# A change to a kernel

A Trainium2 kernel in raw Bass. Each change is traced through the code before it is run; then its result is given, and at the end why.

## The inputs

From the reference program:

~~~python
D_MODEL = 1024
BATCH = 1
SEQ = 256
DEPTH = 2
DEC_BATCH = 8
DEC_SEQ = 8
PAST_LEN = 2048
PAGE_SIZE = 128
GLA_HEADS = 4
GLA_DK = D_MODEL // 16
GLA_DV = D_MODEL // 8
GLA_LOWRANK = 16
GLA_TAU = 16.0
RET_HEADS = 4
RET_DK = D_MODEL // 16
RET_DV = D_MODEL // 8
ROPE_BASE = 10000.0
MIX_CHUNK = 32
XA_HEADS = 4
XA_DH = D_MODEL // 8
MEM_LEN = 256
D_FF = ((8 * D_MODEL // 3 + 255) // 256) * 256
CONV_W = 3
NORM_EPS = 1e-6
N_BRANCH = 3
SPLIT_SIZES = (GLA_HEADS * GLA_DK, GLA_HEADS * GLA_DK, GLA_HEADS * GLA_DV, GLA_HEADS * GLA_DV, GLA_LOWRANK,
               RET_HEADS * RET_DK, RET_HEADS * RET_DK, RET_HEADS * RET_DV, RET_HEADS * RET_DV,
               XA_HEADS * XA_DH, N_BRANCH * D_MODEL)
IN_COLS = sum(SPLIT_SIZES)
kernel_name = 'gla_retnet_memxattn_convffn_step'
~~~

The reference program's inputs, by name, type and shape:

~~~text
x_prompt: float32 [1, 256, 1024]
x_sample: float32 [8, 8, 1024]
mem_prompt: float32 [1, 256, 1024]
state_gla: float32 [2, 8, 4, 64, 128]
state_ret: float32 [2, 8, 4, 64, 128]
state_ffn_conv: float32 [2, 8, 2, 2816]
cache_mem_k: float32 [2, 8, 256, 4, 128]
cache_mem_v: float32 [2, 8, 256, 4, 128]
norm1_g: float32 [2, 1024]
w_in: float32 [2, 1024, 6672]
gla_a_up: float32 [2, 16, 256]
gla_a_b: float32 [2, 256]
gla_onorm_g: float32 [2, 512]
ret_gnorm_g: float32 [2, 512]
mem_norm_g: float32 [2, 1024]
w_mem_kv: float32 [2, 1024, 1024]
w_br_gla: float32 [2, 512, 1024]
w_br_ret: float32 [2, 512, 1024]
w_br_xa: float32 [2, 512, 1024]
b_gate: float32 [2, 3072]
w_out: float32 [2, 1024, 1024]
norm2_g: float32 [2, 1024]
w_up: float32 [2, 1024, 5632]
conv_w: float32 [2, 3, 2816]
conv_b: float32 [2, 2816]
w_down: float32 [2, 2816, 1024]
final_g: float32 [1024]
~~~

## The kernel

This version passes the check below. Parts that the changes do not touch are left out, as marked.

~~~python
import math
from contextlib import ExitStack
import concourse.bass as bass
import numpy as np
from concourse import mybir
D_MODEL, SEQ, DEPTH, DEC_BATCH, DEC_SEQ, PAST = 1024, 256, 2, 8, 8, 2048
HEADS, DK, DV, LOWRANK, CHUNK, MEM = 4, 64, 128, 16, 32, 256
D_FF, CONV_W, ROPE_BASE = 2816, 3, 10000.0
P = 128
KT_ = D_MODEL // P
NS = DEC_BATCH * DEC_SEQ
T = SEQ + NS
NCH = SEQ // CHUNK
# ... lines 14 to 16 left out
UW = 8 * P
XSCALE = float(DV) ** -0.5
U_PAR, U_MK, U_MV, U_GA, U_XQ, U_QK, U_GV, U_RV, U_SIL, U_GATE = 0, 1, 5, 9, 10, 14, 22, 26, 30, 38
U_BR, U_OUT, U_UP1, U_DN1, U_UP2, U_DN2, UNITS = 62, 74, 82, 106, 118, 138, 148
C_N1, C_N2, C_MN, C_BG, C_CW, C_CB, C_AB, C_ON, C_GN, C_AU = 0, 8, 16, 24, 48, 114, 136, 138, 142, 146
C_CS = C_AU + 256
NPAR = C_CS + FT * 16
K_ID, K_ONE, K_CEN, K_PERM, K_MASK, K_COS, K_SIN = 0, 128, 256, 384, 512, 832, 1152
K_DQ, K_DK, K_RST, K_DE, K_BM, K_CM, NCON = 1472, 2112, 2752, 3072, 3076, 3084, 3088
def build_trunk(nc, w, x_in, mem_in, cache_k, cache_v, st_in, consts, final_g,
                y_out, pst_out, sst_out, conv_out, mk_out, mv_out):
    f32, f32r, u32 = mybir.dt.float32, mybir.dt.float32r, mybir.dt.uint32
# ... lines 29 to 31 left out
    with ctx:
        def sb(name, shape, dt=f32):
            return ctx.enter_context(nc.sbuf_tensor(name, shape, dt))
        def sem(name):
            return ctx.enter_context(nc.semaphore(name))
        raw = sb("raw", [P, 4, UW])
        whi = sb("whi", [P, 4, UW], f32r)
        wlo = sb("wlo", [P, 2, UW], f32r)
        x = sb("x", [P, KT_, T])
        hh = sb("hh", [P, KT_, T], f32r)
        hl = sb("hl", [P, KT_, T], f32r)
        oh = sb("oh", [P, 12, T], f32r)
        ol = sb("ol", [P, 12, T], f32r)
        par = sb("par", [P, NPAR])
        con = sb("con", [P, NCON])
# ... lines 47 to 57 stand in the diff
            free[0] += n
            assert free[0] <= ARENA, free[0]
            return free[0] - n
        def at(o, *dims):
            n = math.prod(dims)
            v = arena[:, o:o + n]
            if len(dims) == 2:
                v = v.rearrange("p (a b) -> p a b", a=dims[0])
            if len(dims) == 3:
                v = v.rearrange("p (a b c) -> p a b c", a=dims[0], b=dims[1])
            return v
        o_qk = ar(8 * T)
        qd, kd = at(o_qk, 4, T), at(o_qk + 4 * T, 4, T)
        o_v = ar(6 * 512)
        vt = at(o_v, 2, 3, 512)
        memraw = at(o_v, KT_, MEM)
        o_sil = ar(8 * T)
        sil = at(o_sil, 8, T)
        o_ke = ar(4 * T)
        ke = at(o_ke, 4, T)
        o_kt = ar(4 * 3 * P)
        kT = at(o_kt, 4, 3, P)
        o_gn = ar(4 * T)
        o_g = ar(24 * T)
        G = at(o_g, 24, T)
        o_s = ar(4736 + 1024)
        S = at(o_s, NCH, P)
# ... lines 85 to 91 stand in the diff
        pT = at(o_g + 8448, 2, 2, MEM)
        sS = at(o_g + 9472, 512)
        zsb, tmpa, ln1 = at(o_sil, 2, T), at(o_sil + 2 * T, 2, T), at(o_sil + 4 * T, 2, T)
# ... lines 95 to 101 stand in the diff
        AP_ = 258 + 80
        apad = [at(o_g + i * 340, 340) for i in range(2)]
        cc = [[at(o_g + 700 + (3 * i + k) * 340, 340) for k in range(3)] for i in range(2)]
        gg = [at(o_g + 2800 + i * 340, 340) for i in range(2)]
        ff = at(o_g + 3500, 2, T)
        ident, ones, cent, perm = (con[:, k:k + P] for k in (K_ID, K_ONE, K_CEN, K_PERM))
        pb = [ctx.enter_context(nc.psum_tensor(f"bank{i}", [P, 512], f32)) for i in range(8)]
        A, C, B = pb[0:2], pb[2:4], pb[4:8]
        loaded = [sem(f"unit_loaded{i}") for i in range(4)]
        hi_ready, lo_ready, unit_done = sem("hi_ready"), sem("lo_ready"), sem("unit_done")
        x_in_s, con_s, mem_s, fg_s = sem("x_loaded"), sem("consts_loaded"), sem("mem_loaded"), sem("final_g_loaded")
        cache_s = [sem(f"cache_loaded{i}") for i in range(4)]
        st_s = [sem(f"state_loaded{i}") for i in range(2)]
        out_s = {n: sem(f"stored_{n}") for n in ("mk", "mv", "pst", "sst0", "sst1", "conv", "y")}
        sq_ready, sq_used = sem("square_ready"), sem("square_summed")
        rs_ready, hf_ready, hh_ready, hl_ready = sem("rms_ready"), sem("normed_ready"), sem("normed_hi_ready"), sem("normed_lo_ready")
        mf_ready, mh_ready, ml_ready = sem("mem_normed"), sem("mem_hi_ready"), sem("mem_lo_ready")
        evac = sem("scalar_evacuated")
        memv_ready = sem("memv_ready")
        xscore, xmax, xexp, xp_ready = sem("xscores_done"), sem("xmax_ready"), sem("xexp_ready"), sem("xprobs_ready")
        xpt, xpt_ready, xo_done, xoh, xol = sem("xprobs_turned"), sem("xprobsT_ready"), sem("xout_done"), sem("xout_hi"), sem("xout_lo")
        xk_used, xv_used, xst = sem("cache_k_used"), sem("cache_v_used"), sem("sample_scoresT_ready")
        z_done, ln_ready, b_ready, eb_ready = sem("z_done"), sem("ln_ready"), sem("cumsum_ready"), sem("decays_ready")
        rot_done, rot_used, ke_ready, qd_ready = sem("rot_done"), sem("rot_used"), sem("kend_ready"), sem("qdkd_ready")
        v_ready, kt_done, kt_ready, ktm_ready, ktc_ready = (sem(n) for n in ("v_ready", "kendT_done", "kendT_ready", "kendT_of_batches", "kendT_of_chunks"))
        up_done, sc_done, scm_ready, s_ready = sem("chunk_updates_done"), sem("scores_done"), sem("scores_masked"), sem("states_ready")
        o_done, us_done, snew = sem("o_done"), sem("sample_updates_done"), sem("sample_states_new")
        osb_ready, xc_done, gsq_ready, gss_done, gsr_ready = sem("o_copied"), sem("o_centred"), sem("o_squared"), sem("o_square_summed"), sem("o_rms_ready")
        of_ready, ohr, olr = sem("o_final"), sem("o_hi_ready"), sem("o_lo_ready")
        sig_ready, sil_ready = sem("sigmoid_ready"), sem("silu_ready")
        br_used, mg_ready, mgh, mgl = sem("branch_products_used"), sem("merged_ready"), sem("merged_hi"), sem("merged_lo")
        x_ready = sem("x_updated")
# ... lines 134 to 139 stand in the diff
        block = ctx.enter_context(nc.Block())
        @block.sync
        def _(sp):
            sp.dma_start(con[:, :], consts).then_inc(con_s, 16)
# ... lines 144 to 155 left out
        def _(pool):
# ... lines 157 to 161 left out
            with pool.Fori(0, DEPTH) as l:
                pool.wait_ge(hi_ready, l * UNITS + 1)
                pool.sem_inc(lo_ready, 1)
# ... lines 165 to 173 left out
        def _(act):
            l = [0]
            def link(ins):
                act_n[0] += 1
                ins.then_inc(act_c, 1)
                return ins
# ... lines 180 to 210 left out
            with act.Fori(0, DEPTH) as lv:
# ... lines 212 to 249 left out
                def xexp_(e):
# ... lines 251 to 254 left out
                    for a in range(2):
                        i = nc.scalar.activation(pp[:, e % 2, a, :], bank[:, a * MEM:(a + 1) * MEM], ACT.Exp,
                                                 bias=sml[:, 4 * e + 2 + a:4 * e + 3 + a], scale=XSCALE,
# ... lines 258 to 331 left out
                act.wait_ge(xk_used, lv * 8 + 8)
                nc.scalar.activation(sS, C[1][:, :], ACT.Copy).then_inc(xst, 1)
# ... lines 334 to 337 left out
                for u in (U_GV + 2, U_GV + 3):
                    done(u)
                    if u == U_RV - 1:
                        for a in range(3):
                            nc.scalar.activation(vt[:, 0, a, :], B[a][:, :], ACT.Copy).then_inc(v_ready, 1)
                    hi(u + 4)
                xturn(4)
                for u in range(U_RV, U_SIL):
                    done(u)
                    if u == U_SIL - 1:
                        for a in range(3):
                            nc.scalar.activation(vt[:, 1, a, :], B[a][:, :], ACT.Copy).then_inc(v_ready, 1)
# ... lines 350 to 356 left out
                act.wait_ge(xol, lv * 5 + 5)
                for p in range(2):
                    act.dma_start(s0[:, p], st_in[lv, p]).then_inc(st_s[p], 16)
                for p in range(4):
                    act.wait_ge(kt_done, lv * 4 + p + 1)
                    nc.scalar.activation(kT[:, p].rearrange("p a b -> p (a b)"), B[p][:, 0:3 * P], ACT.Copy).then_inc(kt_ready, 1)
                def gated(u):
                    done(u)
                    if u < U_GATE:
                        i = u - U_SIL
                        nc.scalar.activation(sil[:, i, :], A[u % 2][:, 0:T], ACT.Sigmoid).then_inc(sig_ready, 1)
                    else:
                        j = u - U_GATE
                        nc.scalar.activation(G[:, j, :], A[u % 2][:, 0:T], ACT.Sigmoid,
                                             bias=par[:, C_BG + j:C_BG + j + 1]).then_inc(evac, 1)
                    hi(u + 4)
                for p in range(4):
# ... lines 374 to 405 stand in the diff
                        act.wait_ge(out_s[f"sst{p}"], lv * 32 + 16)
                        act.dma_start(s0[:, p], st_in[lv, p + 2]).then_inc(st_s[p], 16)
                for mp in range(4):
                    for b in range(3):
# ... lines 410 to 412 left out
                    for mm in range(2):
                        m = 2 * mp + mm
                        act.wait_ge(mg_ready, lv * 8 + m + 1)
                        nc.scalar.activation(hh[:, m, :], mf[:, m, :], ACT.Copy).then_inc(mgh, 1)
# ... lines 417 to 423 left out
                for j in range(KT_):
                    act.wait_ge(hf_ready, lv * 16 + 8 + j + 1)
                    nc.scalar.activation(hh[:, j, :], hf[:, j, :], ACT.Copy).then_inc(hh_ready, 1)
                def up_pair(j, s, k, banks, u, iv):
# ... lines 428 to 437 left out
                    nc.scalar.activation(cout[:, k, 2:18].rearrange("p (b t) -> p b t", b=8), ps[:, :, 6:8], ACT.Copy).then_inc(a_ready, 1)
                def ups(u0, n, j0, banks):
                    with act.Fori(0, n // 2) as i:
                        for s in range(2):
# ... lines 442 to 449 left out
                            nc.scalar.activation(oh[:, i * 2 + s, :], ff[:, s, :], ACT.Copy).then_inc(fh_ready, 1)
# ... lines 451 to 477 left out
            act.dma_start(y_out, hf).then_inc(out_s["y"], 16)
            act.wait_ge(out_s["y"], 16)
        @block.vector
        def _(dve):
            l = [0]
            V = nc.vector
            def link(ins):
                dve_n[0] += 1
                ins.then_inc(dve_c, 1)
                dve.wait_ge(dve_c, l[0] * DVE_PER + dve_n[0])
            V.memset(zp[:, 0:1], EPS).then_inc(prol, 1)
            V.memset(zp[:, 1:2], GEPS).then_inc(prol, 1)
            dve.wait_ge(rs_ready, 1)
            V.reciprocal(rmem[:, :], rs[:, 0:MEM]).then_inc(prol, 1)
# ... lines 492 to 503 stand in the diff
                        dve.wait_ge(hh_ready, hv + j + 1)
                        V.tensor_tensor(out=hl[:, j, :], in0=hf[:, j, :], in1=hh[:, j, :].bitcast(f32),
                                        op=ALU.subtract).then_inc(hl_ready, 1)
            with dve.Fori(0, DEPTH) as lv:
# ... lines 508 to 510 left out
                for j in range(KT_):
                    V.scalar_tensor_tensor(out=memraw[:, j, :], in0=memraw[:, j, :], scalar=par[:, C_MN + j:C_MN + j + 1],
                                           in1=rmem[:, :], op0=ALU.mult, op1=ALU.mult).then_inc(mf_ready, 1)
# ... lines 514 to 518 left out
                def xmaxes(e):
# ... lines 520 to 523 left out
                    V.tensor_scalar(sml[:, 4 * e + 2:4 * e + 4], sml[:, 4 * e:4 * e + 2], -XSCALE, None, ALU.mult).then_inc(xmax, 1)
# ... lines 525 to 533 left out
                def xlo(e):
# ... lines 535 to 539 left out
                    V.tensor_tensor(out=o, in0=i0, in1=i1.bitcast(f32), op=ALU.subtract).then_inc(xol, 1)
# ... lines 541 to 558 left out
                for p in range(2):
                    dve.wait_ge(eb_ready, lv * 2 + p + 1)
                    dve.wait_ge(evac, lv * EVACS + 13)
                    V.tensor_tensor(out=ke[:, p, :], in0=kd[:, p, :], in1=ee[:, p, :], op=ALU.mult).then_inc(ke_ready, 1)
# ... lines 563 to 566 left out
                    V.scalar_tensor_tensor(out=qd[:, p, :], in0=qd[:, p, :], scalar=float(DK) ** -0.5, in1=eb[:, p, :],
                                           op0=ALU.mult, op1=ALU.mult).then_inc(qd_ready, 1)
# ... lines 569 to 572 left out
                def rope(r):
                    p, buf = 2 + r % 2, kd if r < 2 else qd
                    if r == 3:
                        dve.wait_ge(qd_ready, lv * 4 + 3)
# ... lines 577 to 579 left out
                    V.tensor_tensor(out=rt[:, 0, :], in0=C[0][:, 0:T], in1=con[:, K_SIN:K_SIN + T], op=ALU.mult).then_inc(rot_used, 1)
# ... lines 581 to 584 left out
                    if r >= 2:
                        i.then_inc(qd_ready, 1)
# ... lines 587 to 589 left out
                    V.tensor_scalar(ke[:, p, SEQ:T], kd[:, p, SEQ:T], con[:, K_DE + 2 * (p - 2) + 1:K_DE + 2 * (p - 2) + 2], None,
                                    ALU.mult).then_inc(ke_ready, 1)
# ... lines 592 to 595 left out
                xmaxes(4)
                xnorm(4)
                rope(2)
                rope(3)
# ... lines 600 to 627 stand in the diff
                    for c in range(NCH):
                        upd = B[c // 4][:, (c % 4) * P:(c % 4) * P + P]
                        if p < 2:
                            dec = sml[:, 40 + 8 * p + c:41 + 8 * p + c]
                        else:
                            dec = con[:, K_DE + 2 * (p - 2):K_DE + 2 * (p - 2) + 1]
                        if c == 0:
                            i = V.tensor_copy(S[:, 0, :], upd)
                        else:
                            i = V.scalar_tensor_tensor(out=S[:, c, :], in0=S[:, c - 1, :], scalar=dec, in1=upd, op0=ALU.mult, op1=ALU.add)
                        if c < NCH - 1:
# ... lines 639 to 646 stand in the diff
                        upd = B[2 + b // 4][:, (b % 4) * P:(b % 4) * P + P]
                        dec = zdec[:, p, b:b + 1] if p < 2 else con[:, K_DE + 2 * (p - 2) + 1:K_DE + 2 * (p - 2) + 2]
                        i = V.scalar_tensor_tensor(out=s0[:, p % 2, b, :], in0=s0[:, p % 2, b, :], scalar=dec, in1=upd, op0=ALU.mult, op1=ALU.add)
                        if b < 7:
                            link(i)
# ... lines 652 to 672 stand in the diff
                for mp in range(4):
                    for b in range(3):
                        dve.wait_ge(unit_done, lv * UNITS + U_BR + 3 * mp + b + 1)
                        for mm in range(2):
                            m = 2 * mp + mm
                            V.tensor_tensor(out=(acc if b == 0 else mt)[:, mm, :], in0=BR[b][mm][:, 0:T], in1=G[:, 8 * b + m, :],
                                            op=ALU.mult).then_inc(br_used, 1)
# ... lines 680 to 692 left out
                for m in range(KT_):
                    dve.wait_ge(unit_done, lv * UNITS + U_OUT + m + 1)
                    V.tensor_tensor(out=x[:, m, :], in0=x[:, m, :], in1=A[m % 2][:, 0:T], op=ALU.add).then_inc(x_ready, 1)
# ... lines 696 to 698 left out
                def ups(j0, n, banks, u0):
                    base = dve_n[0]
                    dve.sem_inc(carrier, 1)
                    with dve.Fori(0, n // 2) as i:
# ... lines 703 to 705 left out
                        for s in range(2):
# ... lines 707 to 712 left out
                            V.scalar_tensor_tensor(out=cc[s][2][:, 0:336], in0=apad[s][:, 2:338], scalar=cw(2), in1=cc[s][1][:, 0:336],
                                                   op0=ALU.mult, op1=ALU.add).then_inc(c_ready, 1)
# ... lines 715 to 742 left out
        def _(pe):
            l = [0]
            MM = nc.tensor.matmul
# ... lines 746 to 748 left out
            def three(out, s, c, n, xh, xl, first, last, flip=False):
                wh, wl = whi[:, s % 4, c:c + n], wlo[:, s % 2, c:c + n]
                prods = ((wh, xh), (wh, xl), (wl, xh))
                for i, (a, b) in enumerate(prods):
                    if flip:
                        a, b = b, a
                    r = MM(out, a, b, start=first and i == 0, stop=last and i == 2, skip_group_check=True)
                return r
            def wait_bank(u):
# ... lines 758 to 761 left out
                elif U_XQ <= u < U_GV:
                    pe.wait_ge(evac, l[0] * EVACS + (u - U_GA) + 3)
                elif U_SIL <= u < U_SIL + 2:
                    pe.wait_ge(evac, l[0] * EVACS + 17)
                elif U_SIL + 2 <= u < U_GATE + 2:
                    pe.wait_ge(sil_ready, l[0] * 8 + u - U_SIL - 1)
                elif U_GATE + 2 <= u < U_BR:
                    pe.wait_ge(evac, l[0] * EVACS + 17 + u - U_GATE - 1)
                elif U_OUT <= u < U_OUT + 2:
# ... lines 771 to 790 stand in the diff
                MM(bank[:, 0:width], ones, sq[:, j % 2, 0:width], start=j == 0, stop=j == KT_ - 1).then_inc(sq_used, 1)
            pe.wait_ge(con_s, 16)
            for j in range(KT_):
                sumsq(j, j + 1, B[0], MEM)
            for j in range(KT_):
                sumsq(j, 8 + j + 1, A[0])
            with pe.Fori(0, DEPTH) as lv:
                l[0] = lv
                pe.wait_ge(hi_ready, lv * UNITS + 1)
                pe.sem_inc(unit_done, 1)
# ... lines 801 to 810 left out
                for e in range(4):
                    for a in range(2):
                        r = MM(B[e][:, a * MEM:(a + 1) * MEM], xq[:, e, a * P:(a + 1) * P], memK[:, e, :], start=True, stop=True,
                               skip_group_check=True)
                    r.then_inc(xscore, 1)
                def turn(e):
                    pe.wait_ge(xp_ready, lv * 5 + e + 1)
                    bank = B[e] if e < 4 else C[1]
                    for m in range(2):
                        for a in range(2):
                            r = nc.tensor.transpose(bank[:, m * MEM + a * P:m * MEM + (a + 1) * P], pp[:, e % 2, a, m * P:(m + 1) * P], ident)
                    r.then_inc(xpt, 1)
                def pv(e):
                    pe.wait_ge(xpt_ready, lv * 5 + e + 1)
# ... lines 825 to 849 stand in the diff
                    if r:
                        pe.wait_ge(rot_used, lv * 4 + r)
                    else:
                        pe.wait_ge(b_ready, lv * 2 + 1)
                    MM(C[0][:, 0:T], perm, buf, start=True, stop=True).then_inc(rot_done, 1)
                unit(U_QK, hh, hl, T)
                unit(U_QK + 1, hh, hl, T)
                for p in range(2):
                    MM(C[p][:, 0:T], par[0:LOWRANK, C_AU + p * P:C_AU + (p + 1) * P], tmpa[0:LOWRANK, 0, :], start=True, stop=True).then_inc(z_done, 1)
                unit(U_QK + 2, hh, hl, T)
# ... lines 860 to 885 stand in the diff
                vunit(U_GV, 0, hh, hl, toks, B)
                pe.wait_ge(xst, lv + 1)
                for a in range(2):
                    for m in range(2):
                        r = nc.tensor.transpose(C[1][:, a * MEM + m * P:a * MEM + (m + 1) * P], sS[:, m * 256 + a * P:m * 256 + (a + 1) * P], ident)
                r.then_inc(xscore, 1)
                vunit(U_GV + 1, 1, hh, hl, toks, B)
                vunit(U_GV + 2, 2, hh, hl, toks, B)
                rot(2)
                turn(4)
                vunit(U_GV + 3, 3, hh, hl, toks, B)
# ... lines 897 to 914 stand in the diff
                    pe.wait_ge(ke_ready, lv * 4 + p + 1)
# ... lines 916 to 983 stand in the diff
                BR = [A, C, B]
                pe.wait_ge(evac, lv * EVACS + 41)
                pe.wait_ge(olr, lv * 8 + 8)
# ... lines 987 to 1001 left out
                def ups(u0, n, j0, banks):
                    pe.sem_inc(carrier, 1)
# ... lines 1004 to 1012 left out
                def downs(u0, n, j0, banks, sums):
                    u = u0
                    for q in range(2):
                        for i in range(n // 2):
# ... lines 1017 to 1026 left out
                            if sums and q == 1 and i < 4:
                                if i == 0:
                                    pe.wait_ge(x_ready, lv * 24 + 20)
                                sumsq(i, lv * 16 + 24 + i + 1, A[0])
                pe.wait_ge(hl_ready, lv * 16 + 16)
                AC = [A[0], A[1], C[0], C[1]]
                ups(U_UP1, FA, 0, AC)
                downs(U_DN1, FA, 0, [B, AC], False)
                pe.wait_ge(x_ready, lv * 24 + 12)
                ups(U_UP2, FB, FA, B)
                pe.wait_ge(x_ready, lv * 24 + 16)
                downs(U_DN2, FB, FA, [AC, B], True)
# ... lines 1039 to 1045 stand in the diff
    c[:, K_ID:K_ID + P] = np.eye(P)
    c[:, K_ONE:K_ONE + P] = 1.0
    c[:, K_CEN:K_CEN + P] = np.eye(P) - 1.0 / P
    for m in range(P):
# ... lines 1050 to 1078 left out
def stream(i, a):
# ... lines 1080 to 1082 left out
    at = np.cumsum([0] + sizes)
    col = {n: w_in[:, at[j]:at[j + 1]] for j, n in enumerate(names)}
    par = np.zeros((P, UW), np.float32)
# ... lines 1086 to 1095 left out
    parts = [par[None], tiles(w_mem[:, :512]), rows(w_mem[:, 512:]), tiles(ga), tiles(col["xq"]), tiles(col["gk"]), tiles(col["gq"]),
             tiles(col["rk"]), tiles(col["rq"]), rows(col["gv"]), rows(col["rv"]), tiles(col["gr"]), tiles(col["rg"]), tiles(col["gates"])]
# ... lines 1098 to 1101 left out
    for t0, n in ((0, FA), (FA, FB)):
# ... lines 1103 to 1141 left out
~~~

## The check

Each version is built for the chip and then run in the instruction-level simulator with its race detector on. The run must end, and the outputs must be finite and agree with the reference within bounds. A version can fail by a data race, a semaphore race, a deadlock, NaN or inf, wrong values, a read of memory that it has not written, or a refusal by the build. The simulator fills memory that was never written with NaN and refuses most reads of bytes that still belong to an earlier tile.

## Change 1, to the kernel above

~~~diff
--- before.py
+++ after.py
@@ -47,11 +47,11 @@
         fg = sb("fg", [P, KT_])
         rmem = sb("rmem", [P, MEM])
         rs = sb("rs", [P, T])
-        rstd = sb("rstd", [P, T])
         cout = sb("cout", [P, FT, 18])
         sml = sb("sml", [P, 64])
         zp = sb("zp", [P, 2])
         zdec = sb("zdec", [P, 2, 8])
+        qz = sb("qz", [P, 2, T])
         arena = sb("arena", [P, ARENA])
         free = [0]
         def ar(n):
@@ -85,7 +85,7 @@
         s0 = at(o_s + 1024, 2, 8, P)
         kTm = at(o_s + 3072, 8, P)
         kTc = at(o_s + 4736, NCH, P)
-        scm = at(o_s + 4096, 2, T)
+        scm = at(o_s + 4096, 2 * T)
         memK, memV, xq = at(o_g, 4, MEM), at(o_g + 1024, 2, 512), at(o_g + 2048, 4, T)
         cache = at(o_g + 3328, 4, 1024)
         pp = at(o_g + 7424, 2, 2, MEM)
@@ -95,7 +95,11 @@
         bcum, eb = at(o_sil + 6 * T, 2, T), at(o_gn, 2, T)
         enb, ee = at(o_sil + 2 * T, 2, T), at(o_sil + 4 * T, 2, T)
         rt = at(o_gn + 2 * T, 2, T)
-        osb, gsq, gri, of_ = at(o_gn, 2, T), at(o_gn + 2 * T, 2, T), at(o_ke, 2, T), at(o_ke + 2 * T, 2, T)
+        osb, gsq, gri, of_ = at(o_gn, 2 * T), at(o_gn + 2 * T, 2 * T), at(o_ke, 2 * T), at(o_ke + 2 * T, 2 * T)
+        PART = (slice(0, 2 * SEQ), slice(2 * SEQ, 2 * T))
+        TOK = (slice(0, SEQ), slice(SEQ, T))
+        def heads(v):
+            return v.rearrange("p (e t) -> p e t", e=2)
         sq, hf = at(o_gn, 2, T), at(o_qk, 8, T)
         acc, mt = at(o_ke, 2, T), at(o_kt, 2, T)
         mf = at(o_qk, 8, T)
@@ -134,6 +138,7 @@
         a_ready, c_ready, g_ready, f_ready, fh_ready, fl_ready = (sem(n) for n in ("a_padded", "conv_ready", "gelu_ready", "ff_ready", "ff_hi", "ff_lo"))
         act_c, dve_c = sem("scalar_chain"), sem("vector_chain")
         prol = sem("prologue_done")
+        qz_ready, qz_zero = sem("padded_queries_ready"), sem("queries_padded_with_zeros")
         carrier = sem("wait_carrier")
         ACT_PER, DVE_PER = PER["act"], PER["dve"]
         act_n, dve_n = [0], [0]
@@ -374,32 +379,32 @@
                     u = U_SIL + 8 * p
                     gated(u)
                     gated(u + 1)
-                    gated(u + 2)
-                    gated(u + 3)
                     act.wait_ge(s_ready, lv * 4 + p + 1)
                     act.dma_start(pst_out[lv, p], S[:, NCH - 1, :]).then_inc(out_s["pst"], 16)
+                    gated(u + 2)
+                    if p >= 2:
+                        act.wait_ge(o_done, lv * 4 + p + 1)
+                        for j in range(2):
+                            nc.scalar.activation(osb[:, PART[j]], C[j][:, 0:2 * (SEQ, NS)[j]], ACT.Copy).then_inc(osb_ready, 1)
+                    gated(u + 3)
+                    if p < 2:
+                        act.wait_ge(o_done, lv * 4 + p + 1)
+                    else:
+                        act.wait_ge(xc_done, lv * 2 + p - 1)
+                    for j in range(2):
+                        nc.scalar.activation(gsq[:, PART[j]], C[j][:, 0:2 * (SEQ, NS)[j]], ACT.Square).then_inc(gsq_ready, 1)
+                    gated(u + 4)
                     act.wait_ge(snew, lv * 4 + p + 1)
                     act.dma_start(sst_out[lv, p], s0[:, p % 2]).then_inc(out_s[f"sst{p % 2}"], 16)
-                    if p >= 2:
-                        for e in range(2):
-                            act.wait_ge(o_done, lv * 8 + 2 * p + e + 1)
-                            nc.scalar.activation(osb[:, e, :], C[e][:, 0:T], ACT.Copy).then_inc(osb_ready, 1)
-                    gated(u + 4)
-                    for e in range(2):
-                        if p < 2:
-                            act.wait_ge(o_done, lv * 8 + 2 * p + e + 1)
-                        else:
-                            act.wait_ge(xc_done, lv * 4 + 2 * (p - 2) + e + 1)
-                        nc.scalar.activation(gsq[:, e, :], C[e][:, 0:T], ACT.Square).then_inc(gsq_ready, 1)
+                    act.wait_ge(gss_done, lv * 4 + p + 1)
+                    for j in range(2):
+                        nc.scalar.activation(gri[:, PART[j]], B[2 + j][:, 0:2 * (SEQ, NS)[j]], ACT.Sqrt, scale=1.0 / DV,
+                                             bias=zp[:, 0:1] if p < 2 else zp[:, 1:2]).then_inc(gsr_ready, 1)
                     gated(u + 5)
-                    for e in range(2):
-                        act.wait_ge(gss_done, lv * 8 + 2 * p + e + 1)
-                        nc.scalar.activation(gri[:, e, :], B[2 + e][:, 0:T], ACT.Sqrt, scale=1.0 / DV,
-                                             bias=zp[:, 0:1] if p < 2 else zp[:, 1:2]).then_inc(gsr_ready, 1)
                     gated(u + 6)
-                    for e in range(2):
-                        act.wait_ge(of_ready, lv * 8 + 2 * p + e + 1)
-                        nc.scalar.activation(oh[:, 2 * p + e, :], of_[:, e, :], ACT.Copy).then_inc(ohr, 1)
+                    for j in range(2):
+                        act.wait_ge(of_ready, lv * 8 + 2 * p + j + 1)
+                        nc.scalar.activation(oh[:, 2 * p:2 * p + 2, TOK[j]], heads(of_[:, PART[j]]), ACT.Copy).then_inc(ohr, 1)
                     gated(u + 7)
                     act.wait_ge(out_s["pst"], lv * 64 + p * 16 + 16)
                     if p < 2:
@@ -492,12 +497,14 @@
             dve.wait_ge(prol, 3)
             dve.wait_ge(con_s, 16)
             dve.wait_ge(fg_s, 16)
+            for e in range(2):
+                V.memset(qz[64 - 64 * e:128 - 64 * e, e, :], 0.0).then_inc(qz_zero, 1)
             dve.sem_inc(f_ready, 8)
             def norm(gain, rv, hv, split):
                 dve.wait_ge(rs_ready, rv)
-                link(V.reciprocal(rstd[:, :], rs[:, :]))
+                link(V.reciprocal(rs[:, :], rs[:, :]))
                 for j in range(KT_):
-                    V.scalar_tensor_tensor(out=hf[:, j, :], in0=x[:, j, :], scalar=gain[:, j:j + 1], in1=rstd[:, :],
+                    V.scalar_tensor_tensor(out=hf[:, j, :], in0=x[:, j, :], scalar=gain[:, j:j + 1], in1=rs[:, :],
                                            op0=ALU.mult, op1=ALU.mult).then_inc(hf_ready, 1)
                 if split:
                     for j in range(KT_):
@@ -600,28 +607,26 @@
                 xlo(4)
                 def silu(i):
                     dve.wait_ge(sig_ready, lv * 8 + i + 1)
-                    V.tensor_tensor(out=sil[:, i, :], in0=sil[:, i, :], in1=A[(U_SIL + i) % 2][:, 0:T], op=ALU.mult).then_inc(sil_ready, 1)
-                for e in range(2):
-                    link(V.memset(scm[:, e, :], 0.0))
-                mask = con[:, K_MASK:K_MASK + T].bitcast(u32)
-                for p in range(4):
+                    V.scalar_tensor_tensor(out=sil[:, i, :], in0=sil[:, i, :], scalar=par[:, C_ON + i:C_ON + i + 1],
+                                           in1=A[(U_SIL + i) % 2][:, 0:T], op0=ALU.mult, op1=ALU.mult).then_inc(sil_ready, 1)
+                def pair_operands(p):
+                    dve.wait_ge(qd_ready, lv * 4 + p + 1)
+                    for e in range(2):
+                        V.tensor_copy(qz[64 * e:64 * e + 64, e, :], qd[64 * e:64 * e + 64, p, :]).then_inc(qz_ready, 1)
                     dve.wait_ge(kt_ready, lv * 4 + p + 1)
-                    if p:
-                        dve.wait_ge(us_done, lv * 4 + p)
                     for a in range(2):
-                        i = V.tensor_tensor(out=kTc[:, 4 * a:4 * a + 4, :], in0=kT[:, p, a:a + 1, :].to_broadcast([P, 4, P]),
-                                            in1=con[:, K_CM:K_CM + 4].rearrange("p (b o) -> p b o", o=1).to_broadcast([P, 4, P]), op=ALU.mult)
-                        if a == 0:
-                            link(i)
-                        else:
-                            i.then_inc(ktc_ready, 1)
+                        V.tensor_tensor(out=kTc[:, 4 * a:4 * a + 4, :], in0=kT[:, p, a:a + 1, :].to_broadcast([P, 4, P]),
+                                        in1=con[:, K_CM:K_CM + 4].rearrange("p (b o) -> p b o", o=1).to_broadcast([P, 4, P]),
+                                        op=ALU.mult).then_inc(ktc_ready, 1)
                     V.tensor_tensor(out=kTm[64:128, :, :], in0=kT[64:128, p, 2:3, :].to_broadcast([64, 8, P]),
                                     in1=con[64:128, K_BM:K_BM + 8].rearrange("p (b o) -> p b o", o=1).to_broadcast([64, 8, P]),
                                     op=ALU.mult).then_inc(ktm_ready, 1)
-                    for e in range(2):
-                        dve.wait_ge(sc_done, lv * 8 + 2 * p + e + 1)
-                        dve.sem_inc(carrier, 1)
-                        V.copy_predicated(scm[:, e, :], mask, C[e][:, 0:T]).then_inc(scm_ready, 1)
+                link(V.memset(scm[:, :], 0.0))
+                mask = con[:, K_MASK:K_MASK + T].bitcast(u32)
+                pair_operands(0)
+                for p in range(4):
+                    if p == 0:
+                        silu(0)
                     dve.wait_ge(up_done, lv * 4 + p + 1)
                     if p:
                         dve.wait_ge(out_s["pst"], lv * 64 + p * 16)
@@ -639,8 +644,14 @@
                             link(i)
                         else:
                             i.then_inc(s_ready, 1)
+                    dve.wait_ge(sc_done, lv * 4 + p + 1)
+                    dve.sem_inc(carrier, 1)
+                    for e in range(2):
+                        V.copy_predicated(scm[:, e * SEQ:(e + 1) * SEQ], mask[:, 0:SEQ], C[0][:, e * SEQ:(e + 1) * SEQ]).then_inc(scm_ready, 1)
+                        V.copy_predicated(scm[:, 2 * SEQ + e * NS:2 * SEQ + (e + 1) * NS], mask[:, SEQ:T],
+                                          C[1][:, e * NS:(e + 1) * NS]).then_inc(scm_ready, 1)
                     if p == 0:
-                        for i in range(4):
+                        for i in range(1, 4):
                             silu(i)
                     dve.wait_ge(us_done, lv * 4 + p + 1)
                     for b in range(DEC_BATCH):
@@ -652,21 +663,25 @@
                         else:
                             i.then_inc(snew, 1)
                     if p == 0:
-                        for i in range(4, 7):
-                            silu(i)
+                        silu(4)
+                        silu(5)
+                    if p < 3:
+                        pair_operands(p + 1)
                     if p:
                         dve.wait_ge(olr, lv * 8 + 2 * p)
-                    for e in range(2):
-                        dve.wait_ge(gsr_ready, lv * 8 + 2 * p + e + 1)
-                        link(V.reciprocal(gri[:, e, :], gri[:, e, :]))
-                        g = par[:, (C_ON if p < 2 else C_GN) + (2 * p + e) % 4:(C_ON if p < 2 else C_GN) + (2 * p + e) % 4 + 1]
-                        link(V.scalar_tensor_tensor(out=of_[:, e, :], in0=C[e][:, 0:T], scalar=g, in1=gri[:, e, :], op0=ALU.mult, op1=ALU.mult))
-                        V.tensor_tensor(out=of_[:, e, :], in0=of_[:, e, :], in1=sil[:, 2 * p + e, :], op=ALU.mult).then_inc(of_ready, 1)
+                    for j in range(2):
+                        dve.wait_ge(gsr_ready, lv * 8 + 2 * p + j + 1)
+                        link(V.reciprocal(gri[:, PART[j]], gri[:, PART[j]]))
+                        if p == 0 and j == 0:
+                            silu(6)
+                        link(V.tensor_tensor(out=of_[:, PART[j]], in0=C[j][:, 0:2 * (SEQ, NS)[j]], in1=gri[:, PART[j]], op=ALU.mult))
+                        V.tensor_tensor(out=heads(of_[:, PART[j]]), in0=heads(of_[:, PART[j]]), in1=sil[:, 2 * p:2 * p + 2, TOK[j]],
+                                        op=ALU.mult).then_inc(of_ready, 1)
                     if p == 0:
                         silu(7)
-                    for e in range(2):
-                        dve.wait_ge(ohr, lv * 8 + 2 * p + e + 1)
-                        V.tensor_tensor(out=ol[:, 2 * p + e, :], in0=of_[:, e, :], in1=oh[:, 2 * p + e, :].bitcast(f32),
+                    for j in range(2):
+                        dve.wait_ge(ohr, lv * 8 + 2 * p + j + 1)
+                        V.tensor_tensor(out=ol[:, 2 * p:2 * p + 2, TOK[j]], in0=heads(of_[:, PART[j]]), in1=oh[:, 2 * p:2 * p + 2, TOK[j]].bitcast(f32),
                                         op=ALU.subtract).then_inc(olr, 1)
                 dve.wait_ge(evac, lv * EVACS + 41)
                 BR = [A, C, B]
@@ -771,20 +786,30 @@
                     pe.wait_ge(br_used, l[0] * 24 + 24)
                 elif U_OUT + 2 <= u < U_UP1:
                     pe.wait_ge(x_ready, l[0] * 24 + u - U_OUT - 1)
-            def unit(u, xh, xl, n, first_wait=None):
+            def unit(u, xh, xl, n, first_wait=None, small=None):
                 wait_bank(u)
                 ready(u)
                 for k in range(KT_):
                     if first_wait is not None:
                         pe.wait_ge(first_wait[0], first_wait[1] + k + 1)
-                    r = three(A[u % 2][:, 0:n], u, k * P, P, xh[:, k, 0:n], xl[:, k, 0:n], k == 0, k == KT_ - 1)
+                    wh, wl, o = whi[:, u % 4, k * P:(k + 1) * P], wlo[:, u % 2, k * P:(k + 1) * P], A[u % 2][:, 0:n]
+                    for i, (a, b) in enumerate(((wh, xh), (wh, xl), (wl, xh))):
+                        r = MM(o, a, b[:, k, 0:n], start=k == 0 and i == 0, stop=k == KT_ - 1 and i == 2, skip_group_check=True)
+                        if small is not None and k * 3 + i < 23:
+                            small(k * 3 + i)
                 r.then_inc(unit_done, 1)
-            def vunit(u, i, xh, xl, toks, banks):
+            def vunit(u, i, xh, xl, toks, banks, small=None):
                 ready(u)
                 for kk in range(2):
                     k = 2 * i + kk
+                    wh, wl = whi[:, u % 4, kk * 512:(kk + 1) * 512], wlo[:, u % 2, kk * 512:(kk + 1) * 512]
                     for a, t0 in enumerate(toks):
-                        r = three(banks[a][:, :], u, kk * 512, 512, xh[:, k, t0:t0 + P], xl[:, k, t0:t0 + P], k == 0, k == KT_ - 1, True)
+                        for j, (x_, w_) in enumerate(((xh, wh), (xl, wh), (xh, wl))):
+                            r = MM(banks[a][:, :], x_[:, k, t0:t0 + P], w_, start=k == 0 and j == 0, stop=k == KT_ - 1 and j == 2,
+                                   skip_group_check=True)
+                            n = kk * 3 * len(toks) + 3 * a + j
+                            if small is not None and n < 17:
+                                small(n)
                 r.then_inc(unit_done, 1)
             def sumsq(j, n, bank, width=T):
                 pe.wait_ge(sq_ready, n)
@@ -825,25 +850,28 @@
                     for m in range(2):
                         r = MM(B[e][:, 0:SEQ], memV[:, m, e * P:(e + 1) * P], pT[:, e % 2, m, :], start=m == 0, stop=m == 1, skip_group_check=True)
                     r.then_inc(xo_done, 1)
-                def sample_scores(b):
-                    pe.wait_ge(cache_s[b % 4], lv * 64 + 16 * (1 + b // 4))
-                    for h in range(4):
-                        for m in range(2):
-                            o = m * 256 + b * 32 + h * 8
-                            r = MM(C[1][:, o:o + 8], cache[:, b % 4, h * MEM + m * P:h * MEM + (m + 1) * P], xq[:, h, SEQ + 8 * b:SEQ + 8 * b + 8],
-                                   start=True, stop=True, skip_group_check=True)
-                    r.then_inc(xk_used, 1)
-                def sample_values(b):
-                    pe.wait_ge(cache_s[b % 4], lv * 64 + 16 * (3 + b // 4))
-                    for h in range(4):
-                        for m in range(2):
-                            o = h * 64 + b * 8
-                            r = MM(C[1][:, o:o + 8], cache[:, b % 4, m * 512 + h * P:m * 512 + (h + 1) * P],
-                                   pT[:, 0, m, b * 32 + h * 8:b * 32 + h * 8 + 8], start=m == 0, stop=m == 1, skip_group_check=True)
-                    if b < 7:
-                        r.then_inc(xv_used, 1)
-                    else:
-                        r.then_inc(xo_done, 1)
+                def sample_scores(b0, i):
+                    if i >= 16:
+                        return
+                    b, h, m = b0 + i // 8, i // 2 % 4, i % 2
+                    if i % 8 == 0:
+                        pe.wait_ge(cache_s[b % 4], lv * 64 + 16 * (1 + b // 4))
+                    o = m * 256 + b * 32 + h * 8
+                    r = MM(C[1][:, o:o + 8], cache[:, b % 4, h * MEM + m * P:h * MEM + (m + 1) * P], xq[:, h, SEQ + 8 * b:SEQ + 8 * b + 8],
+                           start=True, stop=True, skip_group_check=True)
+                    if i % 8 == 7:
+                        r.then_inc(xk_used, 1)
+                def sample_values(b0, i):
+                    if i >= 16:
+                        return
+                    b, h, m = b0 + i // 8, i // 2 % 4, i % 2
+                    if i % 8 == 0:
+                        pe.wait_ge(cache_s[b % 4], lv * 64 + 16 * (3 + b // 4))
+                    o = h * 64 + b * 8
+                    r = MM(C[1][:, o:o + 8], cache[:, b % 4, m * 512 + h * P:m * 512 + (h + 1) * P],
+                           pT[:, 0, m, b * 32 + h * 8:b * 32 + h * 8 + 8], start=m == 0, stop=m == 1, skip_group_check=True)
+                    if i % 8 == 7:
+                        r.then_inc(xo_done if b == 7 else xv_used, 1)
                 def rot(r):
                     buf = (kd if r < 2 else qd)[:, 2 + r % 2, :]
                     pe.wait_ge(evac, lv * EVACS + 9 + 4 + r + 1)
@@ -860,26 +888,18 @@
                 unit(U_QK + 3, hh, hl, T)
                 turn(0)
                 turn(1)
-                unit(U_QK + 4, hh, hl, T)
                 pe.wait_ge(ln_ready, lv * 2 + 2)
-                sample_scores(0)
-                sample_scores(1)
-                unit(U_QK + 5, hh, hl, T)
+                unit(U_QK + 4, hh, hl, T, small=lambda i: sample_scores(0, i))
+                unit(U_QK + 5, hh, hl, T, small=lambda i: sample_scores(2, i))
                 pv(0)
                 pv(1)
                 turn(2)
                 turn(3)
-                sample_scores(2)
-                sample_scores(3)
-                unit(U_QK + 6, hh, hl, T)
+                unit(U_QK + 6, hh, hl, T, small=lambda i: sample_scores(4, i))
                 rot(0)
-                sample_scores(4)
-                sample_scores(5)
-                unit(U_QK + 7, hh, hl, T)
+                unit(U_QK + 7, hh, hl, T, small=lambda i: sample_scores(6, i))
                 pv(2)
                 pv(3)
-                sample_scores(6)
-                sample_scores(7)
                 rot(1)
                 toks = (0, P, T - P)
                 pe.wait_ge(xol, lv * 5 + 3)
@@ -897,18 +917,8 @@
                 rot(3)
                 pe.wait_ge(xpt_ready, lv * 5 + 5)
                 pe.wait_ge(v_ready, lv * 6 + 3)
-                vunit(U_RV, 0, hh, hl, toks, B)
-                for b in (0, 1):
-                    sample_values(b)
-                vunit(U_RV + 1, 1, hh, hl, toks, B)
-                for b in (2, 3):
-                    sample_values(b)
-                vunit(U_RV + 2, 2, hh, hl, toks, B)
-                for b in (4, 5):
-                    sample_values(b)
-                vunit(U_RV + 3, 3, hh, hl, toks, B)
-                for b in (6, 7):
-                    sample_values(b)
+                for i in range(4):
+                    vunit(U_RV + i, i, hh, hl, toks, B, lambda n: sample_values(2 * i, n))
                 pe.wait_ge(v_ready, lv * 6 + 6)
                 pe.wait_ge(xol, lv * 5 + 4)
                 for p in range(4):
@@ -916,68 +926,78 @@
                     for a, t0 in enumerate(toks):
                         r = nc.tensor.transpose(B[p][:, a * P:(a + 1) * P], ke[:, p, t0:t0 + P], ident)
                     r.then_inc(kt_done, 1)
-                def gated(u):
-                    unit(u, hh, hl, T)
+                def gated(u, small=None):
+                    unit(u, hh, hl, T, small=small)
+                def chunk_update(p, i):
+                    if i >= 2 * NCH:
+                        return
+                    c, e = i // 2, i % 2
+                    h = 2 * (p % 2) + e
+                    r = MM(B[c // 4][64 * e:64 * e + 64, (c % 4) * P:(c % 4) * P + P], kTc[:, c, 64 * e:64 * e + 64],
+                           vt[:, p // 2, c // 4, h * P:(h + 1) * P], start=True, stop=True, skip_group_check=True)
+                    if i == 2 * NCH - 1:
+                        r.then_inc(up_done, 1)
+                def sample_update(p, i):
+                    if i >= 2 * DEC_BATCH:
+                        return
+                    b, e = i // 2, i % 2
+                    h = 2 * (p % 2) + e
+                    r = MM(B[2 + b // 4][64 * e:64 * e + 64, (b % 4) * P:(b % 4) * P + P], kTm[64:128, b, 64 * e:64 * e + 64],
+                           vt[64:128, p // 2, 2, h * P:(h + 1) * P], start=True, stop=True, skip_group_check=True, tile_position=(64, 64 * e))
+                    if i == 2 * DEC_BATCH - 1:
+                        r.then_inc(us_done, 1)
+                def output(p, i):
+                    if i < 6:
+                        e, a = i % 2, i // 2
+                        h = 2 * (p % 2) + e
+                        if a < 2:
+                            o, t0 = C[0][:, e * SEQ + a * P:e * SEQ + (a + 1) * P], e * SEQ + a * P
+                            MM(o, vt[:, p // 2, a, h * P:(h + 1) * P], scm[:, t0:t0 + P], start=i == 0, stop=False, skip_group_check=True)
+                        else:
+                            t0 = 2 * SEQ + e * NS
+                            MM(C[1][:, e * NS:(e + 1) * NS], vt[:, p // 2, 2, h * P:(h + 1) * P], scm[:, t0:t0 + NS], start=e == 0, stop=False,
+                               skip_group_check=True)
+                    elif i < 6 + NCH - 1:
+                        c = i - 5
+                        MM(heads(C[0][:, :])[:, :, c * CHUNK:(c + 1) * CHUNK], S[:, c - 1, :], qz[:, :, c * CHUNK:(c + 1) * CHUNK],
+                           start=False, stop=c == NCH - 1, skip_group_check=True)
+                    elif i < 6 + NCH - 1 + DEC_BATCH:
+                        b = i - 6 - NCH + 1
+                        r = MM(heads(C[1][:, 0:2 * NS])[:, :, 8 * b:8 * b + 8], s0[:, p % 2, b, :], qz[:, :, SEQ + 8 * b:SEQ + 8 * b + 8],
+                               start=False, stop=b == 7, skip_group_check=True)
+                        if b == 7:
+                            r.then_inc(o_done, 1)
+                pe.wait_ge(qz_zero, 2)
+                pe.wait_ge(xol, lv * 5 + 5)
                 for p in range(4):
-                    ty, u = p // 2, U_SIL + 8 * p
+                    u = U_SIL + 8 * p
                     pe.wait_ge(kt_ready, lv * 4 + 4)
-                    pe.wait_ge(qd_ready, lv * 4 + p + 1)
+                    pe.wait_ge(ktc_ready, lv * 8 + 2 * p + 2)
+                    gated(u, lambda i: chunk_update(p, i))
+                    pe.wait_ge(qz_ready, lv * 8 + 2 * p + 2)
                     if p:
                         pe.wait_ge(of_ready, lv * 8 + 2 * p)
-                    else:
-                        pe.wait_ge(xol, lv * 5 + 5)
-                    for e in range(2):
-                        r0 = 64 * e
-                        for a in range(2):
-                            MM(C[e][:, a * P:(a + 1) * P], kd[r0:r0 + 64, p, a * P:(a + 1) * P], qd[r0:r0 + 64, p, a * P:(a + 1) * P],
-                               start=True, stop=True, skip_group_check=True)
-                        MM(C[e][:, SEQ:T], kd[r0:r0 + 64, p, T - P:T], qd[r0:r0 + 64, p, SEQ:T], start=True, stop=True,
-                           skip_group_check=True).then_inc(sc_done, 1)
-                    pe.wait_ge(ktc_ready, lv * 4 + p + 1)
-                    for c in range(NCH):
-                        for e in range(2):
-                            h = 2 * (p % 2) + e
-                            r = MM(B[c // 4][64 * e:64 * e + 64, (c % 4) * P:(c % 4) * P + P], kTc[:, c, 64 * e:64 * e + 64],
-                                   vt[:, ty, c // 4, h * P:(h + 1) * P], start=True, stop=True, skip_group_check=True)
-                    r.then_inc(up_done, 1)
-                    gated(u)
+                    for a in range(2):
+                        MM(heads(C[0][:, :])[:, :, a * P:(a + 1) * P], kd[:, p, a * P:(a + 1) * P], qz[:, :, a * P:(a + 1) * P],
+                           start=True, stop=True, skip_group_check=True)
+                    MM(heads(C[1][:, 0:2 * NS]), kd[:, p, T - P:T], qz[:, :, SEQ:T], start=True, stop=True,
+                       skip_group_check=True).then_inc(sc_done, 1)
                     gated(u + 1)
                     pe.wait_ge(s_ready, lv * 4 + p + 1)
                     pe.wait_ge(st_s[p % 2], lv * 32 + 16 * (1 + p // 2))
-                    for e in range(2):
-                        h, r0 = 2 * (p % 2) + e, 64 * e
-                        pe.wait_ge(scm_ready, lv * 8 + 2 * p + e + 1)
-                        o = C[e]
-                        for a in range(2):
-                            MM(o[:, a * P:(a + 1) * P], vt[:, ty, a, h * P:(h + 1) * P], scm[:, e, a * P:(a + 1) * P], start=a == 0, stop=False,
-                               skip_group_check=True)
-                        MM(o[:, SEQ:T], vt[:, ty, 2, h * P:(h + 1) * P], scm[:, e, SEQ:T], start=False, stop=False, skip_group_check=True)
-                        for c in range(1, NCH):
-                            MM(o[:, c * CHUNK:(c + 1) * CHUNK], S[r0:r0 + 64, c - 1, :], qd[r0:r0 + 64, p, c * CHUNK:(c + 1) * CHUNK],
-                               start=False, stop=False, skip_group_check=True)
-                        for b in range(DEC_BATCH):
-                            r = MM(o[:, SEQ + 8 * b:SEQ + 8 * b + 8], s0[r0:r0 + 64, p % 2, b, :], qd[r0:r0 + 64, p, SEQ + 8 * b:SEQ + 8 * b + 8],
-                                   start=False, stop=b == 7, skip_group_check=True)
-                        r.then_inc(o_done, 1)
+                    pe.wait_ge(scm_ready, lv * 16 + 4 * p + 4)
+                    gated(u + 2, lambda i: output(p, i))
                     pe.wait_ge(ktm_ready, lv * 4 + p + 1)
-                    pe.sem_inc(carrier, 1)
-                    for b in range(DEC_BATCH):
-                        for e in range(2):
-                            h = 2 * (p % 2) + e
-                            r = MM(B[2 + b // 4][64 * e:64 * e + 64, (b % 4) * P:(b % 4) * P + P], kTm[64:128, b, 64 * e:64 * e + 64],
-                                   vt[64:128, ty, 2, h * P:(h + 1) * P], start=True, stop=True, skip_group_check=True, tile_position=(64, 64 * e))
-                    r.then_inc(us_done, 1)
-                    gated(u + 2)
-                    gated(u + 3)
+                    gated(u + 3, lambda i: sample_update(p, i))
                     if p >= 2:
-                        for e in range(2):
-                            pe.wait_ge(osb_ready, lv * 4 + 2 * (p - 2) + e + 1)
-                            MM(C[e][:, 0:T], cent, osb[:, e, :], start=True, stop=True).then_inc(xc_done, 1)
+                        pe.wait_ge(osb_ready, lv * 4 + 2 * (p - 2) + 2)
+                        MM(C[0][:, :], cent, osb[:, PART[0]], start=True, stop=True)
+                        MM(C[1][:, 0:2 * NS], cent, osb[:, PART[1]], start=True, stop=True).then_inc(xc_done, 1)
                     gated(u + 4)
                     pe.wait_ge(snew, lv * 4 + p + 1)
-                    for e in range(2):
-                        pe.wait_ge(gsq_ready, lv * 8 + 2 * p + e + 1)
-                        MM(B[2 + e][:, 0:T], ones, gsq[:, e, :], start=True, stop=True).then_inc(gss_done, 1)
+                    pe.wait_ge(gsq_ready, lv * 8 + 2 * p + 2)
+                    MM(B[2][:, :], ones, gsq[:, PART[0]], start=True, stop=True)
+                    MM(B[3][:, 0:2 * NS], ones, gsq[:, PART[1]], start=True, stop=True).then_inc(gss_done, 1)
                     gated(u + 5)
                     gated(u + 6)
                     gated(u + 7)
@@ -1039,7 +1059,7 @@
                 for m in range(4, KT_):
                     sumsq(m, lv * 16 + 24 + m + 1, A[0])
 EVACS = 41
-PER = {"act": 6, "dve": 195}
+PER = {"act": 6, "dve": 190}
 def constants():
     c = np.zeros((P, NCON), np.float64)
     r = np.arange(P)
~~~

### Trace

1. Hunks in order.
 - SBUF: `rstd` removed, `qz [P,2,T]` added.
 - `scm`, `osb`, `gsq`, `gri` and `of_` become flat 2T views; `PART`, `TOK` and `heads` are new.
 - Semaphores `qz_ready` and `qz_zero` are new.
 - ScalarE: output loop reordered, work split by prompt/sample part instead of by head.
 - VectorE: `qz` zeroed, `norm` inverts `rs` in place, gain folded into `silu`, `pair_operands` built one pair ahead, S before masked scores.
 - TensorE: `unit`/`vunit` take `small`; sample scores, values, updates and outputs run inside units; C[0] holds both heads' prompt, C[1] both heads' samples.
 - `PER["dve"]` goes from 195 to 190.

2. Space, in bytes per partition. raw 16384, whi 16384, wlo 8192, x 10240, hh+hl 20480, oh+ol 30720: 102400. par (402+352)·4 = 3016, con 12352: 117768. Arena slices 2560+3072+2560+1280+1536+1280+7680+5760 = 25728 words = 102912: 220680. fg 32, rmem 1024, rs 1280, cout 1584, sml 256, zp 8, zdec 64: 224928. The old version adds `rstd`, giving 226208; the new adds `qz` (2560), giving 227488. The Trainium skill's SBUF page gives 224 KiB active, 229376, and about 208 KiB after descriptor scratch. The old total already exceeds 208 KiB and passed the build, so the full scratch is not taken here. At most 1888 bytes remain if ARENA equals its slices; its value is left out.

3. Chain count. `scm` memset links go from 2 to 1; four `kTc` links disappear; the output links stay 2·2 per pair. 195−1−4 = 190, as set.

4. Are the zeros in `qz` in the right halves? The memsets write partitions 64–127 of slot 0 and 0–63 of slot 1; the copies write 0–63 of slot 0 and 64–127 of slot 1. A K=128 product with `kd[:, p]` or `S` then keeps one head per slot. TensorE waits `qz_zero` 2 and `qz_ready` lv*8+2p+2, two increments a pair. All bytes have writers.

5. PSUM bits in `output`. i=0 starts C[0] at columns 0–127. The PSUM page says a start clears the whole bank over the quadrants written, here all four. i=1 (256–383), i=2 (128–255) and i=3 (384–511) overwrite on clear bits. i=4 starts C[1], i=5 overwrites columns 64–127. i=6..12 give c=1..7 with `S[:, c-1]`; i=13..20 give b=0..7. A unit calls `small` for 0..22, so i=20 and its `o_done` are reached. No second start falls inside either accumulation.

6. Other index runs. `chunk_update` ends at i=15 with `up_done`; `sample_update` at 15 with `us_done`. `sample_scores(b0, i)` covers two batches, incrementing at i=7 and 15. `vunit` has 2·3·3 = 18 calls, `n < 17`, so 0..16 covers 16. In `sample_values` the m=0/m=1 pair is adjacent; the intervening unit matmuls target B, so the C[1] sum survives.

7. Counts per layer: `scm_ready` 4 per pair, wait lv*16+4p+4; `sc_done`, `o_done`, `gss_done` 4; `xc_done` 2, wait lv*2+p−1 gives 1 and 2; `osb_ready` 4, wait 2 and 4; `ktc_ready` 8; `of_ready`, `ohr`, `olr` and `gsr_ready` 8. Producers and waits agree.

8. Does p=0 deadlock? TensorE runs `gated(U_SIL)` with chunk updates, then scores, unit +1, then waits `s_ready` and `scm_ready`. VectorE does silu(0) after ScalarE's sigmoid, `up_done`, S, `sc_done`, masks. Unit +2 needs `sil_ready` 1, already met. Unit +3 needs 2: silu(1). `us_done` arrives in unit +3; unit +4 needs silu(2). ScalarE waits `snew` after `gated(u+4)`, and VectorE has passed silu(3) and `us_done`. Unit +5 needs 4, +6 needs 5, +7 needs 6: silu(5) precedes any wait on `gsr_ready`. silu(6) needs sigmoid 7, which ScalarE issues after the Sqrts. U_GATE needs `sil_ready` 7, U_GATE+1 needs 8: silu(7), whose sigmoid follows `of_ready`. Every wait has an earlier source.

9. Middle trip, p=2. ScalarE copies C to `osb` after unit +2; TensorE centres after unit +3 on `osb_ready` 2; ScalarE squares on `xc_done` 1 after its `gated(u+3)`. Unit +4 needs only the unit +2 evacuation. No cycle. At p=3 `pair_operands` is skipped and the counts finish.

10. Can `pair_operands(p+1)` overwrite operands still in use? It follows `us_done` of p, carried by a matmul after chunk updates, scores and outputs. The TensorE page says matmuls end in program order, so `qz`, `kTc` and `kTm` are free. `qd` is waited through `qd_ready`, `kT` through `kt_ready`.

11. C reuse: the next pair's scores wait `of_ready` lv*8+2p, after both VectorE reads, which themselves follow ScalarE's squares. For p=0, C[1] is closed by `xol` lv*5+5, and rope(3)'s read of C[0] precedes that increment on VectorE. B[2]/B[3]: `ones` products wait `snew`; sample updates come after `of_ready`, beyond the Sqrt reads. B[0]/B[1] follow the previous `s_ready`.

12. Arena: `scm` is o_s+4096..4736 and `kTc` starts at 4736; `kTm` 3072..4096. They touch but do not overlap. `heads(of_[:, PART[1]])` is 2×64, matching `TOK[1]`.

13. `rs` inverted in place: the reciprocal is linked before its readers. ScalarE waits each `hf_ready` before copying hh, so its next write of `rs` is ordered after those reads.

14. Gains: C_ON+i for i=4..7 reaches 142..145, which is C_GN. `sil` written by silu(0),(1) is read after `gsr_ready`, which follows TensorE's wait on `sil_ready` 3. The values are equal up to rounding.

15. Moved wait: `ln_ready` lv*2+2 now precedes unit U_QK+4, and cache waits sit inside units. ScalarE's ln position and the cache loads' issuer are left out, so a cycle there cannot be decided. In printed order each batch is consumed earlier than before, and `xk_used`/`xv_used` come earlier too.

16. Operand legality: products are at most 512 columns; the strided head outputs stay in one bank; VectorE takes one PSUM input each; two-SBUF-input ops start in equal quadrants.

17. Nothing printed fails. The riskiest new access is pair p+1's `qz` write during pair p, closed by `dve.wait_ge(us_done, lv * 4 + p + 1)`. The remaining doubt is the moved `ln_ready` and cache waits against unseen lines. The forecast is a pass.

Verdict before the run: it passes the check (chance of passing: 82 in 100).

### Result

The version passed the check.

## Why change 1 passed

A near version deadlocked:

~~~text
DeadlockException: Deadlock detected!
simulate(): machine quiescent with 20 timeline(s) still parked — deadlock:
  Core 0: ACT waits for DVE, DVE waits for ACT.
  The program has branches, so an instruction said to be still to come may never run.
  Core 0: ACT is stuck at I-817 (Activation, kernel.py:407): o_final (Sem172) is 1 and must be >= 2. DVE I-2331 (TensorTensor, kernel.py:678) adds 1 on each pass of its loop, and DVE is stuck in that loop at I-2338; 7 more instructions would add to it.
[cut]
~~~

From that version to this one:

~~~diff
--- before.py
+++ after.py
@@ -673,9 +673,11 @@
                         dve.wait_ge(gsr_ready, lv * 8 + 2 * p + j + 1)
                         link(V.reciprocal(gri[:, PART[j]], gri[:, PART[j]]))
-                        if p == 0:
-                            silu(6 + j)
+                        if p == 0 and j == 0:
+                            silu(6)
                         link(V.tensor_tensor(out=of_[:, PART[j]], in0=C[j][:, 0:2 * (SEQ, NS)[j]], in1=gri[:, PART[j]], op=ALU.mult))
                         V.tensor_tensor(out=heads(of_[:, PART[j]]), in0=heads(of_[:, PART[j]]), in1=sil[:, 2 * p:2 * p + 2, TOK[j]],
                                         op=ALU.mult).then_inc(of_ready, 1)
+                    if p == 0:
+                        silu(7)
                     for j in range(2):
                         dve.wait_ge(ohr, lv * 8 + 2 * p + j + 1)
~~~

It holds because no VectorE wait before an `of_ready` increment needs a ScalarE instruction that stands behind the wait for that increment.

For p=0, ScalarE runs `gated(u + 6)`, which gives `sig_ready` 7, then waits `of_ready` lv*8+1 and lv*8+2, and only then runs `gated(u + 7)`, which gives `sig_ready` 8. So `silu(6)`, which waits for 7, may stand inside VectorE's part loop. `silu(7)`, which waits for 8, may not stand before the second `of_ready` increment. The line that keeps this is `silu(7)` under `if p == 0:` after the loop that increments `of_ready`.

The near version called `silu(6 + j)` inside the loop. At j=0 it passed and `of_ready` reached 1. At j=1, `silu(7)` stood before the second increment. The message fits: "o_final (Sem172) is 1 and must be >= 2", with DVE I-2331 the first of the layer's eight increments, already run, and DVE stuck at I-2338, before the second. The semaphore of I-2338 is not printed, but "DVE waits for ACT", and between the first two increments VectorE waits for ScalarE only on `gsr_ready`, which ScalarE raises before its `of_ready` waits, and on the `sig_ready` of `silu(7)`.

`silu(7)` is not too late either: U_GATE+1 waits `sil_ready` 8, and U_GATE only 7. The rule, that an engine's wait blocks its later instructions, comes from the code's order and the message.

On a chip. No chip run of this version is shown, and a pass in the simulator leaves that open.

The trace in hindsight. Step 8 decided it: it placed `silu(6)` on sigmoid 7, issued "after the Sqrts", and `silu(7)` on the sigmoid that "follows `of_ready`". That is the edge which the near version closed into a cycle.

Step 17 names the `qz` write as the riskiest access; its `us_done` wait does close it, but the near run points to `silu(7)`.

Step 2's total assumes ARENA equals its slices, since its value is left out. Step 13 rests on the unprinted writer of `rs`, and step 15 leaves the ln and cache producers undecided. The pass settles that the space suffices and, for the simulator, that the moved `ln_ready` and cache waits do not deadlock.

To carry over. When work is moved into a handshake loop with another engine, ahead of the loop's increment, check on every trip that its wait is fed by an instruction standing before the partner's wait for that same trip's increment, as with `silu(6)` and `silu(7)` here.
